# A change to a kernel

A Trainium2 kernel in Tile. Each change is traced through the code before it is run; then its result is given, and at the end why.

## The inputs

From the reference program:

~~~python
D_MODEL = 1024
BATCH = 1
SEQ = 2048
DEPTH = 1
D_MIX = 2 * D_MODEL
A_HEADS = 16
A_HEAD_DIM = 64
A_WIDTH = A_HEADS * A_HEAD_DIM
A_ROT_DIM = A_HEAD_DIM // 4
DILATED_PATTERNS = ((128, 1), (512, 4), (2048, 16))
MLA_HEADS = 8
MLA_Q_RANK = 256
MLA_KV_RANK = 128
MLA_NOPE_DIM = 64
MLA_ROPE_DIM = 32
MLA_V_DIM = 64
MLA_WIDTH = MLA_HEADS * MLA_V_DIM
N_MEM = 256
MEM_HEADS = 4
MEM_HEAD_DIM = 128
MEM_WIDTH = MEM_HEADS * MEM_HEAD_DIM
ROPE_THETA = 500000.0
Q_BLOCK = 128
NORM_EPS = 1e-5
NEG_INF = -1e30
DEEPNORM_ALPHA = (2 * DEPTH) ** 0.25
DEEPNORM_BETA = (8 * DEPTH) ** -0.25
IN_SPLITS = (A_WIDTH, A_WIDTH, A_WIDTH, A_WIDTH,
             MLA_Q_RANK, MLA_KV_RANK, MLA_ROPE_DIM, MLA_WIDTH,
             MEM_WIDTH, MEM_WIDTH)
D_IN = sum(IN_SPLITS)
kernel_name = "hymba_dilated_mla_memory_deepnorm"
_first_inputs = setup_inputs
_narrow_inputs = setup_inputs
~~~

The reference program's inputs, by name, type and shape:

~~~text
x: float32 [1, 2048, 1024]
mem: float32 [1, 256, 1024]
positions: int32 [1, 2048]
g_emb: float32 [1024]
b_emb: float32 [1024]
w_in: float32 [1, 1024, 6048]
g_cq: float32 [1, 256]
g_ckv: float32 [1, 128]
w_uq: float32 [1, 256, 768]
w_ukv: float32 [1, 128, 1024]
w_mem_kv: float32 [1, 1024, 1024]
g_out_a: float32 [1, 1024]
g_out_b: float32 [1, 512]
g_out_m: float32 [1, 512]
w_out: float32 [1, 2048, 1024]
g_post: float32 [1, 1024]
b_post: float32 [1, 1024]
~~~

## The kernel

This version passes the check below. Parts that the changes do not touch are left out, as marked.

~~~python
import math
from collections import deque
from contextlib import ExitStack
import concourse.bass as bass
import concourse.tile as tile
from concourse import mybir
from concourse.masks import make_identity
from concourse._compat import with_exitstack
F32 = mybir.dt.float32
F32R = mybir.dt.float32r
F16 = mybir.dt.float16
BF16 = mybir.dt.bfloat16
I32 = mybir.dt.int32
# ... lines 14 to 18 left out
S, D, P = 2048, 1024, 128
NT, NCH, NQ = S // P, D // P, S // 512
AH, AE = 16, 64
BH, BR = 8, 32
MH = 4
EPS = 1e-5
# ... lines 25 to 36 left out
def two_pi_parts():
    import numpy as np
    parts, rest = [], 2.0 * math.pi
    for bits in (8, 8, 8):
# ... lines 41 to 43 left out
        parts.append(v)
        rest -= v
    parts.append(float(np.float32(rest)))
    return parts
@with_exitstack
def tile_layer(ctx: ExitStack, tc: tile.TileContext, x, mem, pos, invf, sgn, g_embT, b_embT, g_emb, b_emb, w_in,
# ... lines 50 to 55 left out
        for kind, (bufs, width) in kinds.items():
# ... lines 57 to 69 left out
    def scratch(name, shape, dt=F32):
        return dram.tile(shape, dt, name=name)
    qh_n = scratch("qh_n", [AH, AE, S])
    q_r = scratch("q_r", [AH, 2 * AE, S])
    k_n = scratch("k_n", [AH, 2 * AE, S + WRAP])
    kh_r = scratch("kh_r", [AH, AE, S])
    mraw = scratch("mraw", [AH, 48, P])
    mneg = scratch("mneg", [AH, S])
    va_d = scratch("va_d", [AH // 2, S + WRAP, 258], F16)
    un_a = scratch("un_a", [1, AH * AE], BF16)
    oa_d = scratch("oa_d", [3, S, AH * 65])
# ... lines 81 to 96 left out
    h_d = scratch("h_d", [S, D])
# ... lines 98 to 105 left out
    nc.vector.memset(eps_t, EPS)
# ... lines 107 to 110 left out
    def rsqrt(pool, dst, var, tag, bufs=2):
        shp = list(var.shape)
        sd = pool.tile(shp, F32, tag=tag + "a", bufs=bufs, name="rs_sd")
        nc.scalar.activation(sd, var, AF.Sqrt, bias=eps_t, scale=1.0)
        y0 = pool.tile(shp, F32, tag=tag + "b", bufs=bufs, name="rs_y0")
        nc.vector.reciprocal(y0, sd)
        t0 = pool.tile(shp, F32, tag=tag + "a", bufs=bufs, name="rs_t0")
        nc.vector.tensor_tensor(out=t0, in0=y0, in1=y0, op=ALU.mult)
        t1 = pool.tile(shp, F32, tag=tag + "c", bufs=bufs, name="rs_t1")
        nc.vector.scalar_tensor_tensor(out=t1, in0=var, scalar=EPS, in1=t0, op0=ALU.add, op1=ALU.mult)
        t2 = pool.tile(shp, F32, tag=tag + "a", bufs=bufs, name="rs_t2")
        nc.vector.tensor_scalar(out=t2, in0=t1, scalar1=-0.5, scalar2=1.5, op0=ALU.mult, op1=ALU.add)
        nc.vector.tensor_tensor(out=dst, in0=y0, in1=t2, op=ALU.mult)
    def mm3(ps, chunks, between=None):
        n = 3 * len(chunks)
        i = 0
        for sh, sl, mh, ml in chunks:
            if between is not None:
                between()
            for a, b in ((sh, mh), (sh, ml), (sl, mh)):
                nc.tensor.matmul(ps, R(a), R(b), start=(i == 0), stop=(i == n - 1))
                i += 1
    fill = deque()
    def step():
        if fill:
            f = fill.popleft()
# ... lines 137 to 141 left out
    def drain():
        while fill:
            step()
    def paced(idle, rate):
        calls = [0]
        def between():
            calls[0] += 1
            k = calls[0] - idle
            if k > 0:
                for _ in range(int(k * rate) - int((k - 1) * rate)):
# ... lines 152 to 158 left out
    def split_weights(pool, src, n, tag="w", raws=1):
# ... lines 160 to 164 left out
        nc.gpsimd.tensor_tensor(out=R(wl[:]), in0=raw, in1=wh, op=ALU.subtract)
        return wh, wl
    def value_block(vpool, chunks, vnat, unscale_row, dst, vt_bufs=1, both=False):
# ... lines 168 to 177 left out
        nc.vector.tensor_scalar(out=am[:, 0:1].bitcast(I32), in0=am[:, 1:2].bitcast(I32), scalar1=0x7F800000,
                                scalar2=None, op0=ALU.bitwise_and)
        nc.vector.tensor_scalar(out=am[:, 2:3], in0=am[:, 0:1], scalar1=2.0 ** -13, scalar2=None, op0=ALU.mult)
# ... lines 181 to 186 left out
        for n in range(NQ):
            c = slice(n * 512, (n + 1) * 512)
            nc.scalar.activation(vh[:, c], vt[:, c], AF.Copy, scale=am[:, 3:4])
            nc.vector.scalar_tensor_tensor(out=vl[:, c], in0=vt[:, c], scalar=am[:, 3:4], in1=vh[:, c],
                                           op0=ALU.mult, op1=ALU.subtract)
        def turn(half, src, o):
            def go():
# ... lines 194 to 202 left out
                if half == 1 and o and dst is not None:
                    dst_t = dst.rearrange("(t p) c -> p t c", p=P)
# ... lines 205 to 210 left out
    with ExitStack() as p1:
# ... lines 212 to 223 left out
        def norm_in(p0, g):
            ts = slice(2 * g, 2 * g + 2)
            xs, mvs = [], p0.tile([P, 2, 2], F32, tag="mv", bufs=2, name="mv")
            for i in range(2):
                t = 2 * g + i
                xt = p0.tile([P, D], F32, tag="xt", bufs=6, name="xt")
                nc.sync.dma_start(out=xt, in_=x[t * P:(t + 1) * P, :])
                layer_stats(p0, xt, mvs[:, i, :])
                xs.append(xt)
            nc.vector.tensor_copy(stats[:, 0, ts], mvs[:, :, 0])
            rsqrt(p0, stats[:, 1, ts], mvs[:, :, 1], "rs")
            for i in range(2):
                t = 2 * g + i
                nc.vector.tensor_scalar(out=xs[i], in0=xs[i], scalar1=stats[:, 0, t:t + 1], scalar2=stats[:, 1, t:t + 1],
                                        op0=ALU.subtract, op1=ALU.mult)
            n, half = g // 2, slice(256 * (g % 2), 256 * (g % 2) + 256)
            for c in range(0, NCH, 2):
# ... lines 241 to 249 left out
                nc.gpsimd.tensor_tensor(out=R(hl[n][:, c:c + 2, half]), in0=hf, in1=hh[n][:, c:c + 2, half], op=ALU.subtract)
        def weights(b):
            wh, wl = split_weights(wpool, w_in[b], D)
# ... lines 253 to 259 left out
        class Sink:
# ... lines 261 to 267 left out
            def take(self, src, n):
# ... lines 269 to 274 left out
                if self.is_q:
                    lr = self.lr[:].rearrange("p (r j) -> p r j", r=16)[:, :, n * 32:(n + 1) * 32]
                    nc.vector.tensor_tensor(out=R(lr), in0=to_r(src), in1=to_r(hi[:]), op=ALU.subtract)
                else:
                    lo = sk.tile([P, 512], F32, tag="st_l", name="st_l")
                    nc.vector.tensor_tensor(out=R(lo[:]), in0=src, in1=hi, op=ALU.subtract)
# ... lines 281 to 288 left out
        def tables():
            with tc.tile_pool(name="tg", bufs=1, reuse_waits="tile", side="right") as p0:
                pi32 = p0.tile([P, 384], I32, name="pi32")
# ... lines 292 to 295 left out
                pf = p0.tile([P, 384], F32, name="pf")
                nc.vector.tensor_copy(pf, pi32)
                ang = p0.tile([P, 384], F32, name="ang")
                nc.vector.tensor_scalar(out=ang[:, 0:128], in0=pf[:, 0:128], scalar1=fq[:, 0:1], scalar2=None, op0=ALU.mult)
                nc.vector.tensor_scalar(out=ang[:, 128:384], in0=pf[:, 128:384], scalar1=fq[:, 1:2], scalar2=None, op0=ALU.mult)
                for which, turn in ((0, 0.25), (1, 0.0)):
                    k0 = p0.tile([P, 384], F32, tag="tk", bufs=2, name="k0")
                    nc.vector.tensor_scalar(out=k0, in0=ang, scalar1=1.0 / (2.0 * math.pi), scalar2=turn, op0=ALU.mult, op1=ALU.add)
                    k1 = p0.tile([P, 384], F32, tag="tk", bufs=2, name="k1")
                    nc.vector.tensor_scalar(out=k1, in0=k0, scalar1=MAGIC, scalar2=None, op0=ALU.add)
                    k2 = p0.tile([P, 384], F32, tag="tk", bufs=2, name="k2")
                    nc.vector.tensor_scalar(out=k2, in0=k1, scalar1=-MAGIC, scalar2=None, op0=ALU.add)
                    r = ang
                    for i, c in enumerate(two_pi_parts()):
                        r2 = p0.tile([P, 384], F32, tag="tr", bufs=2, name="r2")
                        nc.vector.scalar_tensor_tensor(out=r2, in0=k2, scalar=-c, in1=r, op0=ALU.mult, op1=ALU.add)
                        r = r2
                    r3 = p0.tile([P, 384], F32, tag="tr", bufs=2, name="r3")
                    nc.vector.tensor_scalar(out=r3, in0=r, scalar1=math.pi * 2 * turn, scalar2=None, op0=ALU.add)
# ... lines 315 to 326 left out
        def rotary(is_q):
# ... lines 328 to 330 left out
            for n in range(NQ):
                tb = []
                for which in range(2):
                    t = ro.tile([P, 512], F32, tag=f"trg{which}", name="trg")
                    nc.sync.dma_start(out=t, in_=AP(trig_d[which], n * 512, [[0, 16], [S, 8], [1, 512]]))
                    tb.append(t)
# ... lines 337 to 339 left out
                for first, other, op, sink in ((pa, pb, ALU.subtract, sa), (pb, pa, ALU.add, sb)):
                    t1 = ro.tile([P, 512], F32, tag="rp1", name="rp1")
                    nc.vector.tensor_tensor(out=t1, in0=first, in1=cos, op=ALU.mult)
                    t2 = ro.tile([P, 512], F32, tag="rp2", name="rp2")
                    nc.vector.tensor_tensor(out=t2, in0=other, in1=sin, op=ALU.mult)
# ... lines 345 to 348 left out
        with tc.tile_pool(name="sk", bufs=2, reuse_waits="tile", side="right") as sk:
            with tc.tile_pool(name="p0", bufs=1, side="right") as p0:
# ... lines 351 to 366 left out
            with tc.tile_pool(name="ro", bufs=1, reuse_waits="tile", side="right") as ro:
                rotary(False)
                with tc.tile_pool(name="sl", bufs=2, reuse_waits="tile", side="right") as sl:
# ... lines 370 to 372 left out
        def gate_chunk(g, w, n, between):
# ... lines 374 to 376 left out
            nc.vector.tensor_scalar(out=sg, in0=sg, scalar1=gO[:, g:g + 1], scalar2=None, op0=ALU.mult)
# ... lines 378 to 382 left out
        with tc.tile_pool(name="va", bufs=2, reuse_waits="tile", side="right") as va:
# ... lines 384 to 386 left out
            ge, be = row(va, g_emb, D, "ge"), row(va, b_emb, D, "be")
            def natural(t):
                ht = va.tile([P, D], F32, tag="hn", bufs=2, name="hn")
                nc.sync.dma_start(out=ht, in_=x[t * P:(t + 1) * P, :])
                nc.vector.tensor_scalar(out=ht, in0=ht, scalar1=stats[:, 0, t:t + 1], scalar2=stats[:, 1, t:t + 1],
                                        op0=ALU.subtract, op1=ALU.mult)
                nc.gpsimd.tensor_tensor(out=ht, in0=ht, in1=ge, op=ALU.mult)
                nc.gpsimd.tensor_tensor(out=ht, in0=ht, in1=be, op=ALU.add)
                nc.sync.dma_start(out=h_d[t * P:(t + 1) * P, :], in_=ht)
            for b in range(8):
# ... lines 397 to 400 left out
                fill.extend([None] * 12 + [z for t in turns for z in (t, None)])
            gate_block(0, step)
            drain()
        with tc.tile_pool(name="gm", bufs=2, reuse_waits="tile", side="right") as gm:
            def window_mask(shape, coef, base_lo, base_hi, name):
                m = gm.tile([P, 256], BF16, bufs=1, name=name)
                n = shape[0] * shape[1]
                v = m[:, 0:n].rearrange("p (a b) -> p a b", a=shape[0])
                nc.gpsimd.memset(m, 0.0)
                nc.gpsimd.affine_select(out=v, in_=v, pattern=[[coef[0], shape[0]], [coef[1], shape[1]]], base=base_lo,
                                        channel_multiplier=-1, compare_op=ALU.is_ge, fill=NEG)
                nc.gpsimd.affine_select(out=v, in_=v, pattern=[[-coef[0], shape[0]], [-coef[1], shape[1]]], base=base_hi,
# ... lines 413 to 417 left out
            def maxima(pair):
# ... lines 419 to 423 left out
                for e in range(2):
# ... lines 425 to 427 left out
                    for t in range(16):
                        a, b = max(0, 8 * t - 4), min(128, 8 * t + 12)
                        z = a - (8 * t - 4)
                        jobs.append((q[:, t * P:(t + 1) * P], kr[:, :, a:b], wm1[:, :, z:z + b - a]))
# ... lines 432 to 464 left out
        def memory_kv(p0):
# ... lines 466 to 480 left out
            def finish(b, ps):
                t = p0.tile([P, 2, 256], F32, tag="mkv", bufs=2, name="mkv")
                if b < MH:
                    nc.scalar.copy(R(t[:, 0, :]), ps[:, 0:256])
                    nc.vector.tensor_tensor(out=R(t[:, 1, :]), in0=ps[:, 0:256], in1=t[:, 0, :], op=ALU.subtract)
                    nc.sync.dma_start(out=mkv_d[b], in_=t)
                    return
                vt = p0.tile([P, 256], F32, tag="mvt", bufs=2, name="mvt")
                nc.scalar.copy(vt, ps[:, 0:256])
                def turn():
                    pt = ps_x()
                    for i in range(2):
                        nc.tensor.transpose(pt[:, i * P:(i + 1) * P], vt[:, i * P:(i + 1) * P], ident)
                    pv = pt[:, 0:256].rearrange("p (k e) -> p k e", k=2)
                    nc.scalar.copy(R(t[:, :, 0:P]), pv)
                    nc.vector.tensor_tensor(out=R(t[:, :, P:2 * P]), in0=pv, in1=t[:, :, 0:P], op=ALU.subtract)
                    nc.sync.dma_start(out=mkv_d[b], in_=t)
                fill.insert(2, turn)
            def block(b):
                got = {}
# ... lines 501 to 518 left out
            for i, (_, parts) in enumerate(blocks):
                if i + 2 < len(blocks):
                    weigh, last = blocks[i + 2][0], parts[3]
# ... lines 522 to 524 left out
        with tc.tile_pool(name="pm", bufs=2, reuse_waits="tile", side="right") as pm:
# ... lines 526 to 529 left out
            for h in range(AH):
                ph = slice(8 * h, 8 * h + 8)
                nc.sync.dma_start(out=m1[ph, :], in_=AP(mraw[h], 0, [[256, 8], [1, 256]]))
                nc.sync.dma_start(out=m2[ph, :].rearrange("p (c u) -> p c u", c=4), in_=AP(mraw[h], 16 * P, [[64, 8], [512, 4], [1, 64]]))
                nc.sync.dma_start(out=m3[ph, :].rearrange("p (r j) -> p r j", r=16), in_=AP(mraw[h], 32 * P, [[16, 8], [128, 16], [1, 16]]))
# ... lines 535 to 541 left out
            nc.vector.tensor_scalar(out=R(mx3[:]), in0=mx2, scalar1=-1.0, scalar2=None, op0=ALU.mult)
            for h in range(AH):
# ... lines 544 to 547 left out
        with tc.tile_pool(name="ma", bufs=2, reuse_waits="tile", side="right") as ma:
            scale = P ** -0.5
            def memory_chunk(h, n, kk, mv, qh, ql):
# ... lines 551 to 555 left out
                def scores(i):
                    qs = slice(i * P, (i + 1) * P)
                    sc = ps_x()
                    mm3(sc[:, 0:256], [(qh[:, qs], ql[:, qs], kk[:, 0, :], kk[:, 1, :])])
                    nm = ma.tile([P, 2], F32, tag="mnm", bufs=4, name="mnm")
                    nc.vector.tensor_reduce(out=nm[:, 0:1], in_=sc[:, 0:256], axis=AX.X, op=ALU.max)
                    nc.vector.tensor_scalar(out=nm[:, 1:2], in0=nm[:, 0:1], scalar1=-scale, scalar2=None, op0=ALU.mult)
                    pr = ma.tile([P, 256], F32, tag="mpr", bufs=4, name="mpr")
                    den = ma.tile([P, 1], F32, tag="mdn", bufs=4, name="mdn")
                    nc.scalar.activation(pr, sc[:, 0:256], AF.Exp, bias=nm[:, 1:2], scale=scale, accum_out=den)
                    nc.vector.reciprocal(rd[:, i:i + 1], den)
                    prs[i] = pr
                def turn(i):
# ... lines 569 to 574 left out
                    nc.vector.tensor_tensor(out=R(ptl[:, :, qs]), in0=pv, in1=pth[:, :, qs], op=ALU.subtract)
                def values(i):
# ... lines 577 to 583 left out
                    nc.vector.scalar_tensor_tensor(out=om[:, i, :], in0=po[:, 0:128], scalar=rd[:, i:i + 1], in1=t,
                                                   op0=ALU.mult, op1=ALU.add)
# ... lines 586 to 589 left out
                S_, T_, V_ = ([at(f, i) for i in range(4)] for f in (scores, turn, values))
# ... lines 591 to 595 left out
            for h in range(MH):
# ... lines 597 to 601 left out
                for n in range(NQ):
# ... lines 603 to 606 left out
                    nc.vector.tensor_tensor(out=R(ql[:]), in0=ps, in1=qh, op=ALU.subtract)
                    fill.extend(memory_chunk(h, n, kk, mv, qh, ql))
            fill.extend(late)
            drain()
        with tc.tile_pool(name="cl", bufs=2, reuse_waits="tile", side="right") as cl:
# ... lines 612 to 617 left out
            for blocks, width, gain, dst in (((0, 1), 256, gq, (cqh_d, cql_d)), ((2,), 128, gk, (ckh_d, ckl_d))):
                ws = [weights(B_C + b) for b in blocks]
                def norm(n, raw, sqs, blocks=blocks, width=width, gain=gain, dst=dst):
# ... lines 621 to 624 left out
                    var = cl.tile([P, 512], F32, tag="var", bufs=1, name="var")
                    nc.vector.tensor_scalar(out=var, in0=pss, scalar1=1.0 / width, scalar2=None, op0=ALU.mult)
                    rs = cl.tile([P, 512], F32, tag="rs", bufs=1, name="rs")
                    rsqrt(cl, rs, var, "rq", 1)
                    for i in range(len(blocks)):
                        cn = cl.tile([P, 512], F32, tag="cn", bufs=1, name="cn")
                        nc.vector.scalar_tensor_tensor(out=cn, in0=raw[i], scalar=gain[:, i:i + 1], in1=rs, op0=ALU.mult, op1=ALU.mult)
# ... lines 632 to 634 left out
                        nc.gpsimd.tensor_tensor(out=R(lo[:]), in0=cn, in1=ch, op=ALU.subtract)
                        for d, t in zip(dst, (ch, lo)):
                            nc.sync.dma_start(out=(d[i] if len(blocks) > 1 else d[:])[:, c], in_=t)
                for n in range(NQ):
                    raw, sqs = [], []
                    for i, w in enumerate(ws):
# ... lines 641 to 645 left out
                        raw.append(cr)
                        sqs.append(sq)
                    fill.extend([None] * 3 + [lambda n=n, raw=raw, sqs=sqs, norm=norm: norm(n, raw, sqs)])
# ... lines 649 to 651 left out
            def bounds():
# ... lines 653 to 658 left out
                nc.vector.tensor_scalar(out=am[:, 2, :].bitcast(I32), in0=am[:, 1, :].bitcast(I32), scalar1=0x7F800000,
                                        scalar2=None, op0=ALU.bitwise_and)
                nc.vector.tensor_scalar(out=vscale[:, 0, :], in0=am[:, 2, :], scalar1=2.0 ** -13, scalar2=None, op0=ALU.mult)
# ... lines 662 to 666 left out
            fill.append(bounds)
            drain()
        with tc.tile_pool(name="kr", bufs=2, reuse_waits="tile", side="right") as cl:
# ... lines 670 to 672 left out
            for n in range(NQ):
                c = slice(n * 512, (n + 1) * 512)
                tb = []
                for which in range(2):
                    t = cl.tile([64, 512], F32, tag=f"kt{which}", bufs=1, name="kt")
                    nc.sync.dma_start(out=t, in_=AP(trig_d[which], 8 * S + n * 512, [[0, 4], [S, 16], [1, 512]]))
                    tb.append(t)
                ps = project(w, n, step)
                t1 = cl.tile([32, 512], F32, tag="k1", bufs=1, name="k1")
                nc.vector.tensor_tensor(out=t1, in0=ps[0:32, :], in1=tb[0][0:32, :], op=ALU.mult)
                t2 = cl.tile([32, 512], F32, tag="k2", bufs=1, name="k2")
                nc.vector.scalar_tensor_tensor(out=t2, in0=ps[32:64, :], scalar=sg[32:64, :], in1=tb[1][32:64, :], op0=ALU.mult, op1=ALU.mult)
                t3 = cl.tile([32, 512], F32, tag="k3", bufs=1, name="k3")
                nc.vector.tensor_tensor(out=t3, in0=t1, in1=t2, op=ALU.add)
# ... lines 687 to 689 left out
                nc.vector.tensor_tensor(out=R(kl[:]), in0=t3, in1=kh, op=ALU.subtract)
# ... lines 691 to 718 left out
        if True:
            with tc.tile_pool(name="up", bufs=2, side="right", reuse_waits="tile") as up:
                def all_weights(src, n, blocks, name):
                    hi = up.tile([P, blocks, n], F32, bufs=1, name=name + "h")
                    lo = up.tile([P, blocks, n], F32, bufs=1, name=name + "l")
                    for b in range(blocks):
# ... lines 725 to 727 left out
                        nc.gpsimd.tensor_tensor(out=R(lo[:, b, :]), in0=raw[:, 0:n], in1=hi[:, b, :], op=ALU.subtract)
# ... lines 729 to 734 left out
                def split_store(src, dh, dl, engine):
# ... lines 736 to 738 left out
                    engine.tensor_tensor(out=R(lo[:]), in0=src, in1=h, op=ALU.subtract)
                    nc.sync.dma_start(out=dh, in_=h)
                    nc.sync.dma_start(out=dl, in_=lo)
                def up_chunk(n):
# ... lines 743 to 769 left out
                    def rope(which):
# ... lines 771 to 774 left out
                        for first, other, op, r0 in ((pa, pb, ALU.subtract, 64), (pb, pa, ALU.add, 80)):
                            t1 = up.tile([P, 512], F32, tag="u1", bufs=1, name="u1")
                            nc.vector.tensor_tensor(out=t1, in0=first, in1=tb[:, 0, :], op=ALU.mult)
                            t2 = up.tile([P, 512], F32, tag="ul", name="u2")
                            nc.vector.tensor_tensor(out=t2, in0=other, in1=tb[:, 1, :], op=ALU.mult)
                            nc.gpsimd.tensor_tensor(out=t1, in0=t1, in1=t2, op=op)
                            split_store(t1[:], mqh_d[:, r0:r0 + 16, c], mql_d[:, r0:r0 + 16, c], nc.gpsimd)
                    def values(b):
# ... lines 783 to 786 left out
                        nc.vector.scalar_tensor_tensor(out=vl, in0=ps, scalar=vscale[:, 1, b:b + 1], in1=vh, op0=ALU.mult, op1=ALU.subtract)
# ... lines 788 to 800 left out
                    q, k, v, t = ([at(f, b) for b in range(4)] for f in (queries, keys, values, turn))
                    return [load] + [None] * 4 + [q[0], None, q[1], q[2], None, q[3], at(rope, 0), at(rope, 1), v[0], k[0], t[0],
                                                  v[1], k[1], t[1], v[2], k[2], t[2], v[3], k[3], t[3]]
                for n in range(NQ):
                    fill.extend(up_chunk(n))
                fill.popleft()()
# ... lines 807 to 821 left out
                    vals0 = load_values(0)
                    ones_rows(sets[0])
                    for i in range(8):
                        repeat_parts(0, i)
    W2 = 1024
    def probabilities(pool, ps, scale, lo_engine, hi_engine=None, bufs=(4, 6), pair=None):
        pf = pool.tile([P, W2], F32, tag="pf", bufs=bufs[0], name="pf")
        nc.scalar.activation(pf, ps, AF.Exp, bias=shift_t, scale=scale)
        ph, pl = pair or [pool.tile([P, W2], F16, tag=tag, bufs=bufs[1], name=tag) for tag in ("ph", "pl")]
        if hi_engine is None:
            nc.scalar.activation(ph, ps, AF.Exp, bias=shift_t, scale=scale)
        else:
            hi_engine.tensor_copy(ph, pf)
        lo_engine.tensor_tensor(out=pl, in0=pf, in1=ph, op=ALU.subtract)
        return ph, pl
    def attend(po, items):
        n = len(items)
        for i, (ph, pl, v) in enumerate(items):
            nc.tensor.matmul(po[:, 0:65], ph, v[:, 0:65], start=(i == 0), stop=False, skip_group_check=True)
            nc.tensor.matmul(po[:, 0:64], ph, v[:, 65:129], start=False, stop=False, skip_group_check=True)
            nc.tensor.matmul(po[:, 0:65], pl, v[:, 0:65], start=False, stop=(i == n - 1), skip_group_check=True)
    class Pipeline:
        AHEAD = 3
        def __init__(self):
            self.wait = deque()
        def push(self, scores, values):
            finish = scores()
            if len(self.wait) == self.AHEAD:
                self.pop()
            self.wait.append((values, finish()))
        def pop(self):
            values, got = self.wait.popleft()
            values(got)
    pipe = Pipeline()
    def cut(pp, i):
        return pp[0][:, P * i:P * i + P], pp[1][:, P * i:P * i + P]
    hq = ctx.enter_context(tc.tile_pool(name="hq", bufs=1))
    class Head:
        def __init__(self, h):
            self.qh, self.ql, self.kl, self.kh = msets[h % 2]
            nc.gpsimd.memset(self.kh[96:97, :], 1.0)
            nc.sync.dma_start(out=self.qh[0:96, :], in_=mqh_d[h])
# ... lines 864 to 891 left out
    lv = []
    def load_lv(pair):
        nc.sync.dma_start(out=lv[pair % 2][:].rearrange("p (t c) -> p t c", c=258), in_=vb_d[pair].rearrange("(t p) c -> p t c", p=P))
    def latent_units(h):
        def begin():
# ... lines 897 to 900 left out
            if h == 2:
                for t, src in rows4:
                    nc.sync.dma_start(out=t, in_=AP(src, 0, [[0, P], [1, t.shape[1]]]))
        vp = lv[h // 2 % 2][:].rearrange("p (t h c) -> p t h c", h=2, c=129)
# ... lines 905 to 907 left out
        def unit(n, k2):
            c = slice(n * 512, (n + 1) * 512)
            early = h == n == 0 and k2 < 2
            def scores():
                ps = bank("s")
                for i in range(2):
                    kc = slice((2 * k2 + i) * P, (2 * k2 + i + 1) * P)
                    b = ps[:, 512 * i:512 * i + 512]
                    nc.tensor.matmul(b, R(cur.kh[0:97, kc]), R(cur.qh[0:97, c]), start=True, stop=False)
                    nc.tensor.matmul(b, R(cur.kh[0:96, kc]), R(cur.ql[0:96, c]), start=False, stop=False)
                    nc.tensor.matmul(b, R(cur.kl[0:96, kc]), R(cur.qh[0:96, c]), start=False, stop=True)
# ... lines 919 to 925 stand in the diff
                if early:
                    return lambda: probabilities(da, ps, 96 ** -0.5, lo_eng(), pair=early_pairs[k2])
                return lambda: probabilities(la, ps, 96 ** -0.5, lo_eng(), bufs=(3, 5))
            def values(pp):
                if k2 == 0:
                    acc[n] = ps_o()
                po = acc[n]
                for j in range(2):
                    v = vp[:, 2 * k2 + j, e, :]
                    for i in range(4):
                        o = po[:, 65 * i:65 * i + 65]
                        ph, pl = cut(pp, 4 * j + i)
                        nc.tensor.matmul(o, ph, v[:, 0:65], start=(k2 == 0 and j == 0 and i == 0), stop=False, skip_group_check=True)
                        nc.tensor.matmul(o[:, 0:64], ph, v[:, 65:129], start=False, stop=False, skip_group_check=True)
                        nc.tensor.matmul(o, pl, v[:, 0:65], start=False, stop=(k2 == 7 and j == 1 and i == 3), skip_group_check=True)
                if k2 == 7:
                    pv = po[:, 0:260].rearrange("p (i c) -> p i c", c=65)
                    so = la.tile([P, 4, 64], F32, tag="lso", bufs=1, name="lso")
                    rd = la.tile([P, 4, 1], F32, tag="lrd", name="lrd")
                    nc.vector.reciprocal(rd, pv[:, :, 64:65])
                    nc.vector.tensor_tensor(out=so, in0=pv[:, :, 0:64],
                                            in1=rd[:].to_broadcast([P, 4, 64]), op=ALU.mult)
                    nc.sync.dma_start(out=ob_d[512 * n:512 * n + 512, h * 64:h * 64 + 64].rearrange("(t p) c -> p t c", p=P), in_=so)
            return scores, values
        for n in range(NQ):
            for k2 in range(8):
                if (n, k2) == (0, 0 if h else 2):
                    begin()
                if h < 5 and n in (1, 2):
                    if k2 == 0:
                        raws.append(load_raw(la, len(woh), 1))
                    if k2 == 6:
                        high(wo0, raws.pop())
                yield unit(n, k2)
    def all_heads():
        for h in range(BH):
            yield from latent_units(h)
    def maxima_ahead():
        for h in range(BH):
            for m in range(NQ):
                for i in range(16):
                    if 64 * h + 16 * m + i >= 16:
                        heads[h].max_step(m, i)
                        if i == 15:
                            heads[h].max_end()
                            ended.append((heads[h], m))
                        yield
# ... lines 973 to 978 left out
    ahead, mla = maxima_ahead(), all_heads()
    psum(ctx, o=(2, 1))
    p3, ps3 = ctx.enter_context(ExitStack()), ExitStack()
    if True:
# ... lines 983 to 986 left out
        da = p3.enter_context(tc.tile_pool(name="da", bufs=2, reuse_waits="tile"))
        def mask_tile(name):
            t = da.tile([P, 512], BF16, bufs=1, name=name)
            nc.gpsimd.memset(t, 0.0)
            return t
        def keep(t, c0, shape, coef, base, cm):
            v = t[:, c0:c0 + shape[0] * shape[1]].rearrange("p (a b) -> p a b", a=shape[0])
            nc.gpsimd.affine_select(out=v, in_=v, pattern=[[coef[0], shape[0]], [coef[1], shape[1]]], base=base,
                                    channel_multiplier=cm, compare_op=ALU.is_ge, fill=NEG)
        masks = {}
        for pat, shape, coef in ((1, (16, 8), (1, 16)), (2, (4, 32), (1, 4))):
# ... lines 998 to 1000 left out
            for c0 in (0, 256):
                keep(inner, c0, shape, coef, 0, -1)
                keep(inner, c0 + 128, shape, neg, 0, 1)
            keep(edge, 0, shape, neg, 0, 1)
            keep(edge, 0, shape, (0, 0), -64, 1)
            keep(edge, 128, shape, coef, 0, -1)
            keep(edge, 128, shape, (0, 0), 63, -1)
            keep(edge, 256, shape, coef, 0, -1)
            keep(edge, 384, shape, neg, 0, 1)
            masks[pat] = (inner, edge)
        diag = mask_tile("diag")
# ... lines 1012 to 1022 stand in the diff
                return
            if g == 0:
                nc.sync.dma_start(out=AP(oa_d[0], 130 * pair, [[W, P], [P * W, 16], [1, 130]]), in_=st)
                return
            for a in range(4):
                nc.sync.dma_start(out=AP(oa_d[1], 16 * a * W + 130 * pair, [[64 * W, 32], [W, 16], [1, 130]]), in_=st[32 * a:32 * a + 32])
        class Out:
            def __init__(self, pair, e, g):
                self.pair, self.e, self.g, self.stage, self.n, self.po, self.lo = pair, e, g, stage[g][pair % STB[g]], 0, None, 0
            def add(self, items):
# ... lines 1033 to 1037 left out
                if s == 5 or self.n == 16:
                    k = self.n - self.lo
                    nc.vector.tensor_copy(self.stage[:, self.lo:self.n, 65 * self.e:65 * self.e + 65],
                                          self.po[:, 0:65 * k].rearrange("p (t c) -> p t c", c=65))
                    self.po = None
                if self.n == 16 and self.e == 1:
                    store(self.pair, self.g, self.stage)
        def head_units(pair, e, vals):
# ... lines 1046 to 1048 left out
            def score(u, two):
                ps = bank("s")
                for i, (blocks, mask) in enumerate(two):
                    b = ps[:, 512 * i:512 * i + 512]
                    nc.tensor.matmul(b, ident_b, mask, start=True, stop=False, skip_group_check=True)
                    for kt, qt in ((ks, qs), (kk, q1)):
                        c0 = 0
                        for n, key, q_ap in blocks:
                            o, q = b[:, c0:c0 + n], q_ap(qt)
                            if len(q.shape) == 4:
                                o = o.rearrange("p (t a b) -> p t a b", t=q.shape[1], a=q.shape[2])
                            c0 += n
                            nc.tensor.matmul(o, R(kt[:, key]), R(q), start=False, stop=(kt is kk and c0 == 512), skip_group_check=True)
                return lambda: probabilities(da, ps, AE ** -0.5, *engines(u))
# ... lines 1063 to 1072 left out
            def unit1(u):
                def scores():
                    return score(u, [first1 if u == 0 else two1(4 * u), two1(4 * u + 2)])
                def values(pp):
                    if u == 0:
                        kp = []
                        for i, t in enumerate(pp):
                            c = da.tile([P, P], F16, tag=f"kp{i}", name="kp")
                            nc.gpsimd.tensor_copy(c, t[:, P:2 * P])
                            kp.append(c)
# ... lines 1083 to 1088 left out
                    for t in range(max(0, 4 * u - 1), 4 * u + 3):
                        out1.add([(*have[z, t], v1[:, (z - 1) % 16, ve]) for z in (t, t + 1)])
                    if u == 3:
                        out1.add([(*have[z, 15], v1[:, z - 1, ve]) for z in (15, 16)])
                return scores, values
            inner2, edge2 = masks[2]
            out2 = Out(pair, e, 1)
            def unit2(c):
# ... lines 1097 to 1101 left out
                def scores():
                    return score(4 + c, [([(2 * P, key2(4), q2win(slice(0, 4, 3))), (2 * P, key2(1), q2win(slice(0, 2)))], edge2),
                                         ([(2 * P, key2(2), q2win(slice(1, 3))), (2 * P, key2(3), q2win(slice(2, 4)))], inner2)])
                def values(pp):
                    for a, ka, b, kb in ((0, 4, 2, 1), (3, 1, 4, 2), (5, 2, 6, 3), (7, 3, 1, 4)):
                        out2.add([(*cut(pp, i), v2[:, kap - 1, c, ve]) for i, kap in ((a, ka), (b, kb))])
                return scores, values
            out3 = Out(pair, e, 2)
            def unit3(g):
                def scores():
                    return score(8 + g, [([(P, slice(r, r + 16 * 127 + 1, 16), (lambda t, r=r: t[:, r * P:(r + 1) * P]))
                                    for r in range(8 * g + 4 * b, 8 * g + 4 * b + 4)], diag) for b in range(2)])
                def values(pp):
                    for i in range(8):
                        out3.add([(*cut(pp, i), v3[:, 8 * g + i, ve])])
                return scores, values
            for u in range(4):
                yield unit1(u)
            for c in range(4):
                yield unit2(c)
            for g in range(2):
                yield unit3(g)
        def all_units():
            vals = vals0
            for h in range(AH):
                if h % 2 and h + 1 < AH:
# ... lines 1128 to 1131 left out
                if h + 1 < AH:
                    load_head(h + 1)
                    for i, unit in enumerate(units):
                        yield unit
                        for piece in PIECES.get(i, ()):
                            repeat_parts(h + 1, piece)
                        if h + 2 == AH and i == 4:
                            vs0.close()
                    if h + 2 == AH:
                        s0.close()
                else:
                    lvp = late.enter_context(tc.tile_pool(name="lv", bufs=1, side="right"))
                    lv.extend(lvp.tile([P, NT * 258], F16, name=f"lv{i}") for i in range(2))
# ... lines 1145 to 1147 left out
                    for i, unit in enumerate(units):
                        yield unit
                        if i in MAXU:
                            max_tile(head, MAXU.index(i))
                if h % 2 and h + 1 < AH:
# ... lines 1153 to 1163 left out
        with in_order(*EALL):
            for unit in all_units():
                pipe.push(*unit)
            heads[0].max_turn(0, bank("s"))
            early_pairs = [[lv[1][:, W2 * i:W2 * i + W2] for i in (2 * k, 2 * k + 1)] for k in range(2)]
            ps3.close()
            psum(ctx, s=(2, 2), x=(2, 1))
            for _ in range(2):
                pipe.push(*next(mla))
            pipe.pop()
# ... lines 1174 to 1181 stand in the diff
        gp, bp, ua, ub = (t for t, src in rows4)
        wo0 = p4.enter_context(tc.tile_pool(name="wo0", bufs=1))
        woh = []
        wol = []
        ys = [[wo0.tile([P, 2 * D], F32, name=f"y{i}_0") for i in "hl"]]
        finals = {}
        def load_raw(pool, c, bufs=2):
            raw = pool.tile([P, D], F32, tag="wo_raw", bufs=bufs, name="wo_raw")
            nc.sync.dma_start(out=raw, in_=w_out[c * P:(c + 1) * P, :])
            return raw
        def high(pool, raw):
            woh.append(pool.tile([P, D], F32, name=f"woh{len(woh)}"))
            nc.scalar.copy(R(woh[-1][:]), raw)
        def low(pool, raw, engine):
            c = len(wol)
            wol.append(pool.tile([P, D], F32, name=f"wol{c}"))
            engine.tensor_tensor(out=R(wol[c][:]), in0=raw, in1=woh[c], op=ALU.subtract)
        y_of, gates = {}, {}
        def load_gate(t, gt):
            gates[t] = gt
            nc.sync.dma_start(out=gt.rearrange("p (c s) -> p c s", c=NT),
                              in_=gate_d[:, t * P:(t + 1) * P].rearrange("(c p) s -> p c s", p=P))
        def prepare(t):
            rows = slice(t * P, (t + 1) * P)
            oa = fp.tile([P, 2, AH, 65], F32, tag="oa", name="oa")
            W = AH * 65
            nc.sync.dma_start(out=oa[:, 0], in_=AP(oa_d[0], t * P * W, [[W, 8], [8 * W, 16], [1, W]]))
            nc.sync.dma_start(out=oa[:, 1], in_=AP(oa_d[1], (512 * (t % 4) + t // 4) * W, [[64 * W, 8], [4 * W, 16], [1, W]]))
            y = y_of[t] = lv[0][:].bitcast(F32)[:, 0:2 * D]
            if t > 1:
                nc.sync.dma_start(out=y[:, 1024:1536], in_=ob_d[rows, :])
            nc.sync.dma_start(out=y[:, 1536:2048], in_=om_d[rows, :])
            if t > 1:
                load_gate(t, lv[1][:].bitcast(F32)[:, 0:2 * D])
            ht = finals[t] = fp.tile([P, D], F32, tag="ht", bufs=2, name="ht")
            nc.sync.dma_start(out=ht, in_=h_d[rows, :])
            yield
            nc.gpsimd.tensor_tensor(out=oa[:, 0], in0=oa[:, 0], in1=oa[:, 1], op=ALU.add)
# ... lines 1220 to 1232 stand in the diff
            if t <= 1:
                nc.sync.dma_start(out=y[:, 1024:1536], in_=ob_d[rows, :])
            yield
            nc.gpsimd.tensor_tensor(out=y[:, 1024:1536], in0=y[:, 1024:1536], in1=ub, op=ALU.mult)
            ss = fp.tile([P, 4], F32, tag="ss", bufs=2, name="ss")
            groups = ((0, 1024), (1024, 1536), (1536, 2048))
            junk = fp.tile([P, D], BF16, tag="junk", name="junk")
            for g, (a, b) in enumerate(groups):
                nc.scalar.activation(junk[:, 0:b - a], y[:, a:b], AF.Square, accum_out=ss[:, g:g + 1])
                if g != 1:
                    yield
            ms = fp.tile([P, 3], F32, tag="ms", bufs=2, name="ms")
            nc.vector.tensor_scalar(out=ms[:, 0:1], in0=ss[:, 0:1], scalar1=1.0 / 1024, scalar2=None, op0=ALU.mult)
            nc.vector.tensor_scalar(out=ms[:, 1:3], in0=ss[:, 1:3], scalar1=1.0 / 512, scalar2=None, op0=ALU.mult)
            rs = fp.tile([P, 3], F32, tag="rsg", bufs=2, name="rsg")
            rsqrt(fp, rs, ms, "rf")
            yield
            for g, (a, b) in enumerate(groups):
                nc.vector.tensor_scalar(out=y[:, a:b], in0=y[:, a:b], scalar1=rs[:, g:g + 1], scalar2=None, op0=ALU.mult)
        def turn(t, q, pt):
            for i in range(4):
                k = 4 * q + i
                nc.tensor.transpose(pt[:, i * P:(i + 1) * P], y_of[t][:, k * P:(k + 1) * P], ident)
            c = slice(512 * q, 512 * q + 512)
            yh, yl = ys[t % 2]
            y = y_of[t][:, c]
            nc.vector.tensor_tensor(out=y, in0=pt, in1=gates[t][:, c], op=ALU.mult)
            nc.scalar.copy(R(yh[:, c]), y)
            nc.vector.tensor_tensor(out=R(yl[:, c]), in0=y, in1=yh[:, c], op=ALU.subtract)
# ... lines 1262 to 1267 left out
        def products(t, halves, count=1):
            po, (yh, yl) = sums_of(t), ys[t % 2]
            for _ in range(count):
# ... lines 1271 to 1279 left out
        la = la_pool.enter_context(tc.tile_pool(name="la", bufs=2, reuse_waits="tile"))
        msets[1] = head_set(m1.enter_context(tc.tile_pool(name="m1", bufs=1)))
        w0, waiting, prep = [], [], [prepare(0), prepare(1)]
        def low_pool():
            m0.close()
            w0.append(late.enter_context(tc.tile_pool(name="wl0", bufs=1, side="right")))
        def next_low(load):
            if waiting:
                low(w0[0], waiting.pop(), nc.gpsimd)
            if load:
                waiting.append(load_raw(la, len(wol), 1))
        def plan(at, f, *args):
            planned.setdefault(at, []).append(lambda: f(*args))
        plan((7, 0, 0), low_pool)
        for i in range(9):
            plan((7, i // 4, 2 * (i % 4)), next_low, i < 8)
        for t, ats in enumerate(PREPS):
            for at in ats:
                plan(at, next, prep[t], None)
        for q in range(4):
            plan(TURN0[q], lambda q: turn(0, q, ps_x()), q)
        with in_order(*EALL):
            for unit in mla:
                pipe.push(*unit)
            m1.close()
            wr_pool = late.enter_context(ExitStack())
            wr = wr_pool.enter_context(tc.tile_pool(name="wr", bufs=1, side="right"))
            raws = [load_raw(wr, c, 4) for c in range(8, 12)]
            while pipe.wait:
                products(0, (0, 1), 1)
                pipe.pop()
        la_pool.close()
        with in_order(), tc.tile_pool(name="wo1", bufs=1) as rest, ExitStack() as tail:
            for c in range(8, NT):
                raw = raws.pop(0) if raws else load_raw(wr, c, 4)
                if c >= EARLY:
                    high(rest, raw)
                low(rest, raw, nc.gpsimd if c in (9, 12, 15) else nc.vector)
            wr_pool.close()
            yp = tail.enter_context(tc.tile_pool(name="y1", bufs=1))
            ys.append([yp.tile([P, 2 * D], F32, name=f"y{i}_1") for i in "hl"])
            for t in range(NT):
                if t + 1 < NT:
                    for _ in prep[1] if t == 0 else prepare(t + 1):
                        pass
                r, mv, bs = finals.pop(t), fp.tile([P, 2], F32, tag="mvf", name="mvf"), fp.tile([P, 2, 6], F32, tag="bs", name="bs")
                def residual(n):
                    c = slice(n * 512, (n + 1) * 512)
                    nc.vector.scalar_tensor_tensor(out=r[:, c], in0=r[:, c], scalar=ALPHA, in1=sums_of(t)[n], op0=ALU.mult, op1=ALU.add)
# ... lines 1329 to 1341 left out
                rr = fp.tile([P, 1], F32, tag="rrf", name="rrf")
                rsqrt(fp, rr, mv[:, 1:2], "rg")
                for n, engine in ((0, nc.gpsimd if t < NT - 1 else nc.vector), (1, nc.gpsimd)):
                    c = slice(n * 512, (n + 1) * 512)
                    nc.vector.tensor_scalar(out=r[:, c], in0=r[:, c], scalar1=mv[:, 0:1], scalar2=rr, op0=ALU.subtract, op1=ALU.mult)
                    engine.tensor_tensor(out=r[:, c], in0=r[:, c], in1=gp[:, c], op=ALU.mult)
                    engine.tensor_tensor(out=r[:, c], in0=r[:, c], in1=bp[:, c], op=ALU.add)
                nc.sync.dma_start(out=out[t * P:(t + 1) * P, :], in_=r)
_OUT = ((S, D), "float32")
def layouts(inp):
# ... lines 1352 to 1360 left out
    k1, k2 = list(range(4480, 4496)), list(range(4496, 4512))
    cols += (k1 + k2 + k2 + k1) * 2
    def blocks(a):
        r, c = a.shape
# ... lines 1365 to 1374 left out
    return {
# ... lines 1376 to 1382 left out
        "g_emb": f["g_emb"].reshape(1, D),
        "b_emb": f["b_emb"].reshape(1, D),
# ... lines 1385 to 1392 left out
        "g_post": f["g_post"].reshape(1, D),
        "b_post": f["b_post"].reshape(1, D),
    }
def kernel(**inputs):
# ... lines 1397 to 1401 left out
    args = [nc.dram_tensor(f"in_{n}_dram", a.shape, mybir.dt.from_np(a.dtype), kind="ExternalInput").ap() for n, a in arrays.items()]
    shape, dtype = _OUT
    args.append(nc.dram_tensor("out_0_dram", shape, mybir.dt.from_np(np.dtype(dtype)), kind="ExternalOutput").ap())
# ... lines 1405 to 1407 left out
    return r.results[0]["out_0_dram"].reshape(1, S, D)
~~~

## The check

Each version is built for the chip and then run in the instruction-level simulator with its race detector on. The run must end, and the outputs must be finite and agree with the reference within bounds. A version can fail by a data race, a semaphore race, a deadlock, NaN or inf, wrong values, a read of memory that it has not written, or a refusal by the build. The simulator fills memory that was never written with NaN and refuses most reads of bytes that still belong to an earlier tile. Tile gives a tile its slot at its first write; tiles of one tag take their slots in the order in which the code first writes them, while other ready work may be reordered; a deadlock over slots is found when the kernel is built.

## Change 1, to the kernel above

~~~diff
--- before.py
+++ after.py
@@ -919,7 +919,9 @@
                     if i == 0 and ended:
                         last = ended.pop()
                         last[0].max_turn(last[1], ps_x())
-                for _ in range(3 if h == n == 0 and 2 <= k2 < 6 else 2):
+                    elif i == 0 and h == n == 0 and 2 <= k2 < 6:
+                        next(ahead, None)
+                for _ in range(2):
                     next(ahead, None)
                 for f in planned.get((h, n, k2), ()):
                     f()
@@ -1012,11 +1014,13 @@
         for r in range(4):
             keep(diag, r * P, (1, P), (0, 1), 64, -1)
             keep(diag, r * P, (1, P), (0, -1), 64, 1)
+        W, STB = AH * 65, (2, 2, 1)
+        stage = [[None] * n for n in STB]
+        for g, i in ((2, 0), (1, 1), (0, 1), (1, 0), (0, 0)):
+            stage[g][i] = da.tile([P, 16, 130], F32, bufs=1, name=f"so{g}_{i}")
         LO, HI, PIECES = (1, 5, 8), (0, 2, 4, 6, 8), {4: (0, 4), 5: (1, 5), 6: (2, 6), 7: (3, 7)}
         def engines(u):
             return nc.gpsimd if u in LO else nc.vector, nc.vector if u in HI else None
-        W, STB = AH * 65, (2, 2, 1)
-        stage = [[da.tile([P, 16, 130], F32, bufs=1, name=f"so{g}_{i}") for i in range(STB[g])] for g in range(3)]
         def store(pair, g, st):
             if g == 2:
                 nc.sync.dma_start(out=AP(oa_d[2], 130 * pair, [[16 * W, P], [W, 16], [1, 130]]), in_=st)
@@ -1174,8 +1178,8 @@
         p3.close()
     with ExitStack() as p4:
         EARLY, TURNS = 10, (11, 12, 13, 14)
-        PREPS = ((6,3,0),(6,3,3),(6,3,5),(6,3,7),(7,1,4),(7,1,6),(7,1,7),(7,2,0),(7,2,1)), ((7,3,0),(7,3,3),(7,3,4),(7,3,5),(7,3,6),(7,3,6))
-        TURN0 = ((7, 2, 2), (7, 2, 4), (7, 2, 6), (7, 2, 7))
+        PREPS = ((6,0,1),(6,0,5),(6,1,1),(6,1,5),(6,2,2),(6,2,5),(7,1,4),(7,1,6),(7,2,1),(7,2,3),(7,2,5)), ((7,3,4),(7,3,6),(7,3,7))
+        TURN0 = ((7, 3, 0), (7, 3, 1), (7, 3, 2), (7, 3, 3))
         fp = p4.enter_context(tc.tile_pool(name="fin", bufs=1, reuse_waits="tile"))
         rows4 = [(fp.tile([P, n], dt, name=name), src) for src, n, name, dt in
                  ((g_post, D, "gp", F32), (b_post, D, "bp", F32), (un_a, D, "ua", BF16), (un_b, 512, "ub", BF16))]
@@ -1220,13 +1224,17 @@
             nc.sync.dma_start(out=oa[:, 1], in_=oa_d[2, rows, :].rearrange("p (h c) -> p h c", c=65))
             yield
             nc.vector.tensor_tensor(out=oa[:, 0], in0=oa[:, 0], in1=oa[:, 1], op=ALU.add)
+            yield
             rd = fp.tile([P, AH, 1], F32, tag="rd", name="rd")
             nc.vector.reciprocal(rd, oa[:, 0, :, 64:65])
             ya = y[:, 0:1024].rearrange("p (h e) -> p h e", h=AH)
             nc.vector.tensor_tensor(out=ya, in0=oa[:, 0, :, 0:64], in1=rd[:].to_broadcast([P, AH, 64]), op=ALU.mult)
-            if t <= 1:
+            yield
+            if t == 0:
                 oa = fp.tile([P, 2, AH, 65], F32, tag="oa", name="oa")
                 load_gate(t, oa[:].rearrange("p g h c -> p (g h c)")[:, 0:2 * D])
+            elif t == 1:
+                load_gate(t, lv[1][:].bitcast(F32)[:, 0:2 * D])
             yield
             nc.gpsimd.tensor_tensor(out=y[:, 0:1024], in0=y[:, 0:1024], in1=ua, op=ALU.mult)
             yield
~~~

### Trace

1. Hunks in order.
 - Unit scores: the third `next(ahead, None)` of units (0,0,2) to (0,0,5) moves into the `i == 0` branch.
 - Stage tiles: the same five `[P, 16, 130]` F32 tiles in `da`, created in another order; `W, STB` are defined earlier.
 - `PREPS` and `TURN0`: new positions for the pieces of `prepare(0)`, `prepare(1)` and `turn(0, q)`. These touch `lv[0]`, tags `oa`, `ht`, `ss`, and `ps_x`.
 - `prepare`: two more yields; the gate of t == 1 goes to `lv[1]` instead of a second `oa` tile.

2. Maxima count. Does the new `elif` lose a step when `ended` is non-empty? `maxima_ahead` starts at m=1 of head 0, and `ended` gets its first entry from it after 16 steps. Units give 2, 2, then 1+2 for k2 = 2..5. The sums after each are 2, 4, 7, 10, 13, 16. At the `i == 0` point of k2=5 the sum is 13, so `ended` is still empty on all four units (m=0 is turned by the direct call `heads[0].max_turn(0, bank("s"))`). The 16th step comes in the trailing loop of k2=5, and the turn follows in k2=6, as before. The body of `max_step` is left out; it now runs between the closed group of half i=0 (`stop=True`) and the open of half i=1. `max_turn` already stands there with a `ps_x()` bank, and no accumulation group of `ps` is open at that point.

3. Stage tiles. The list (2,0), (1,1), (0,1), (1,0), (0,0) against STB = (2,2,1) covers g=0: 0,1; g=1: 0,1; g=2: 0. All five are set before `Out` reads `stage[g][pair % STB[g]]`. Total bytes are the same and names stay distinct. `W` and `STB` precede `store`. Only addresses within `da` permute.

4. Yields of `prepare(0)` after the change: after `ht`; after the `oa_d[2]` load; after the second add; after the `ya` product; after the gate load; after the `ua` product; after the `ob_d` load; after Square g=0; after Square g=2; after `rsqrt`. That is 10 yields, 11 calls to finish. `PREPS[0]` has 11 entries, so y is scaled at (7,2,5), before `turn(0, 0, ...)` at (7,3,0). The count matches.

5. Late inputs. `ob_d` rows 0..127 are loaded by call 7 at (7,1,4). The head 7, n=0 store is in `values` of (7,0,7). That entry is popped while (7,1,2) is pushed, so the load follows the store in program order and Tile orders them. This closes on `self.pop()` in `push`.

6. Gates and the second tile. For t=0 call 5 at (6,2,2) makes a new `oa` tile after the `ya` product of call 4 at (6,1,5), which is the last read of the old one. `prepare(1)` starts at (7,3,4), after `turn(0, 3, ...)` at (7,3,3) has read gates[0] and y. `PREPS[1]` has 3 calls, ending after the second add; the `lv[1]` gate load is call 5, run in the tail by `for _ in prep[1]`. `while pipe.wait` has emptied the pipeline by then, so head 7's reads of `lv[1]` are earlier in the program. No conflict there.

7. First call of `prepare(0)`, now at (6,0,1), formerly (6,3,0). What does it write? `y = y_of[t] = lv[0][:].bitcast(F32)[:, 0:2 * D]`, then `nc.sync.dma_start(out=y[:, 1536:2048], in_=om_d[rows, :])`. F32 columns 1536..2047 are F16 columns 3072..4095 of `lv[0]`, whose width is 16*258 = 4128. Who still reads `lv[0]`? `vp = lv[h // 2 % 2]`: heads 4 and 5 give 2 % 2 = 0, heads 6 and 7 give `lv[1]`. So `lv[0]` is free only when the last values of head 5 have been issued.

8. The pipeline at that point. `push` runs `finish = scores()` first, then pops if three entries wait, then appends. Before the main loop, the early pushes leave three and `pipe.pop()` leaves two; (0,0,2) fills it to three, and each later push pops one after its scores. After (6,0,0) has been pushed, `wait` holds (5,3,6), (5,3,7), (6,0,0). Next `scores()` of (6,0,1) runs, and its `for f in planned.get((h, n, k2), ()): f()` lies inside `scores`, before the pop. The om load is therefore written ahead of the values of (5,3,6) and (5,3,7).

9. Do those values read the overwritten columns? For (5,3,6) `v = vp[:, 2 * k2 + j, e, :]` with e = 1 takes t = 12, 13. t=12 is F16 columns 12*258+129 = 3225 to 3353; t=13 is 3483 to 3611. For (5,3,7) t=14 is 3741 to 3869 and t=15 is 3999 to 4127. Three lie wholly inside 3072..4095, and the last one mostly. Could the scheduler put the matmuls first? Tile takes dependences from the order of the code: the DMA waits for earlier readers up to (5,3,5), and the later matmuls wait for the DMA as a read after write. So no race is reported, and the matmuls deterministically read om's bytes. At the old position (6,3,0) all waiting entries belonged to head 6.

10. What values result? The bytes are full-precision fp32 outputs of `om`, read as F16 pairs. Each low half is essentially random mantissa bits, so about one in 32 has exponent 31, which is inf or NaN in F16. There are several hundred such halves in each of 128 partitions, and each matmul contracts over all 128. Nearly every even column gets an inf or NaN. Finite random halves up to 65504 would be wrong too. `po` for head 5, n=3 then goes through `tensor_tensor` to `so` and `ob_d` rows 1536..2047, and from there through Square, `rsqrt` and `w_out` into whole output rows.

11. Other writes of call 1: `oa` and `ht` are new tiles in `fp`, and nothing earlier in `fp` holds those tags. The sources `oa_d` and `om_d` are complete long before. The memory is written and in the same tile `lv[0]`, so the stale-byte check has no cause to fire, and nothing waits in a cycle: the DMA depends only on work that is earlier in the code.

12. Weighing: the premature reuse of `lv[0]` at (6,0,1) holds on every schedule. It should surface as NaN or inf in the head 5 sums. Finite wrong values are the weaker alternative, needing no exponent-31 pattern among tens of thousands of halves. The other hunks close. The forecast is failure with NaN or inf.

Verdict before the run: it produces NaN or inf (chance of passing: 4 in 100).

### Result

The version produced NaN or inf.

~~~text
NonfiniteError: lv0_20604 has 112 nan elements, 1.3461538461538463%
~~~

## Trying a fix

Steps 7 to 9 found it: call 1 of prepare(0) at (6,0,1) loads om into `lv[0]` before head 5's last values. In the message, 112 NaN at 1.346 % means 8320 = 128 * 65 elements read, one `v[:, 0:65]` of lv0.

~~~diff
--- before.py
+++ after.py
@@ -1179,5 +1179,5 @@
     with ExitStack() as p4:
         EARLY, TURNS = 10, (11, 12, 13, 14)
-        PREPS = ((6,0,1),(6,0,5),(6,1,1),(6,1,5),(6,2,2),(6,2,5),(7,1,4),(7,1,6),(7,2,1),(7,2,3),(7,2,5)), ((7,3,4),(7,3,6),(7,3,7))
+        PREPS = ((6,0,3),(6,0,5),(6,1,1),(6,1,5),(6,2,2),(6,2,5),(7,1,4),(7,1,6),(7,2,1),(7,2,3),(7,2,5)), ((7,3,4),(7,3,6),(7,3,7))
         TURN0 = ((7, 3, 0), (7, 3, 1), (7, 3, 2), (7, 3, 3))
         fp = p4.enter_context(tc.tile_pool(name="fin", bufs=1, reuse_waits="tile"))
~~~

The push of (6,0,2) pops (5,3,7), so the planned call inside the scores of (6,0,3) comes after head 5's last read of `lv[0]`, and Tile makes the load wait for it. (6,0,2) would still be too early. The other ten calls keep their places, the count stays eleven, and no space is added. A second fault in unprinted lines could have been hidden, but the printed gates, turns and stores close, so a pass is very likely. Chance of passing: 93 in 100.

The patched version passed the check.

The run confirms that the first call at (6,0,3) passes the check; the patched version was not run on a chip. The patch cures the fault: the om load now follows head 5's last reads of `lv[0]` in the code. It gives up two units of the earlier start and keeps the rest of the change. No run tested the other hunks alone.

## Why change 1 failed

The deciding rule comes from the code: `planned` runs inside `scores()`, before `push` pops, so a reused buffer is free only when every waiting reader has been written. Before the change, (6,3,0) protected these lines, since only head 6 was waiting there. Tile's order makes the later matmuls wait for the load, so a chip would compute head 5 from wrong bytes too (not run).

The trace in hindsight. Steps 7 to 9 decided it: the F16 columns, the three waiting entries and the scores-before-pop order all recount correctly.

Step 12 missed the place in "It should surface as NaN or inf in the head 5 sums": the message names `lv0`, and its element count matches the matmul operand, ahead of any sum.

Step 2 rested on the left-out body of `max_step` and said so. The first result settles NaN against finite wrong values but nothing about how the pieces planned after the stop run in the simulator. The patched version ran through those pieces and passed.

To carry over. When a planned load that reuses a buffer is moved earlier in a software pipeline, list the entries still waiting at that exact point, and check whether the plan runs before or after the pop. The bytes that the load overwrites are free only once the code has written out their last waiting reader.
